# A change to a kernel

A Trainium2 kernel in raw Bass. Each change is traced through the code before it is run; then its result is given, and at the end why.

## The inputs

From the reference program:

~~~python
D_MODEL = 1024
BATCH = 1
SEQ = 1024
DEPTH = 1
N_HEADS_ATTN = 8
N_KV_GROUPS = 2
HEADS_PER_GROUP = N_HEADS_ATTN // N_KV_GROUPS
HEAD_DIM = 64
ATTN_WIDTH = N_HEADS_ATTN * HEAD_DIM
KV_WIDTH = N_KV_GROUPS * HEAD_DIM
CMP_BLOCK = 32
CMP_STRIDE = 16
CMP_HIDDEN = 2 * HEAD_DIM
SEL_BLOCK = 64
N_SEL = 16
WINDOW = 512
SEL_QCHUNK = 32
WIN_QBLOCK = 128
ROPE_THETA = 10000.0
FORCE_SCORE = 1.0e4
MASK_VALUE = -1.0e30
SSM_WIDTH = 256
SSM_GROUP = 16
SSM_GROUPS = SSM_WIDTH // SSM_GROUP
SSM_STATE = 64
DT_MIN = 0.001
DT_MAX = 0.1
NORM_EPS = 1e-6
N_BRANCHES = 2
IN_SPLITS = (ATTN_WIDTH, 6 * KV_WIDTH, 3 * N_HEADS_ATTN, ATTN_WIDTH,
             SSM_WIDTH, SSM_WIDTH, N_BRANCHES * D_MODEL)
IN_WIDTH = sum(IN_SPLITS)
IN_OFFSETS = tuple(int(v) for v in np.cumsum(IN_SPLITS)[:-1])
kernel_name = "hybrid_nsa_s5_gated_block"
~~~

The reference program's inputs, by name, type and shape:

~~~text
x: float32 [1, 1024, 1024]
c: float32 [1, 1024]
w_ada: float32 [1, 1024, 3072]
b_ada: float32 [1, 3072]
norm_gain: float32 [1, 1024]
w_in: float32 [1, 1024, 4376]
pe_cmp_k: float32 [1, 32, 64]
w_cmp_k1: float32 [1, 2048, 128]
b_cmp_k1: float32 [1, 128]
w_cmp_k2: float32 [1, 128, 64]
pe_cmp_v: float32 [1, 32, 64]
w_cmp_v1: float32 [1, 2048, 128]
b_cmp_v1: float32 [1, 128]
w_cmp_v2: float32 [1, 128, 64]
lam_re: float32 [1, 16, 64]
lam_im: float32 [1, 16, 64]
log_dt: float32 [1, 16]
b_re: float32 [1, 16, 64, 16]
b_im: float32 [1, 16, 64, 16]
c_re: float32 [1, 16, 16, 64]
c_im: float32 [1, 16, 16, 64]
d_skip: float32 [1, 256]
w_glu: float32 [1, 256, 512]
w_proj_attn: float32 [1, 512, 1024]
w_proj_ssm: float32 [1, 256, 1024]
w_out: float32 [1, 1024, 1024]
final_gain: float32 [1024]
~~~

## The kernel

This version passes the check below. Parts that the changes do not touch are left out, as marked.

~~~python
import math
import numpy as np
import concourse.bass as bass
from concourse import mybir
P = 128
SEQ = 1024
D_MODEL = 1024
KT = D_MODEL // P
ST = SEQ // P
HALF = 512
NC_HALF = SEQ // HALF
HEADS, GROUPS, HD = 8, 2, 64
HPG = HEADS // GROUPS
CMP_BLOCK, CMP_STRIDE = 32, 16
NCMP = (SEQ - CMP_BLOCK) // CMP_STRIDE + 1
PAIRS = CMP_BLOCK // 2
CMP_HIDDEN = 2 * HD
WIN_TILES = 512 // P
EPS = 1e-6
MASK = -1.0e30
MAX_FLOOR = -1.0e29
TINY = 1.0e-30
SG, SC, SS = 16, 16, 64
SW = SG * SC
SSM_T = SG // 2
CH = 8
NCH = SEQ // CH
IN_W = 4376
COL_Q, COL_KV, COL_GATE, COL_U, COL_ZS, COL_MA, COL_MS = 0, 512, 1280, 1816, 2072, 2328, 3352
NGATE = 3 * HEADS
ROUND = 1.5 * 2.0 ** 23
TWO_PI_1, TWO_PI_2, TWO_PI_3 = 6.28125, 0.0019350051879882812, 3.019915981956753e-07
SIN_2PI = 6.2831845
VW = HD + 2
PROWS = 56
CHUNKS = [(COL_U, 256), (COL_ZS, 256), (COL_Q, 256), (COL_Q + 256, 256), (COL_KV, 256),
          (COL_GATE, 280), (COL_GATE + 280, 256), (COL_KV + 256, 256), (COL_KV + 512, 256)]
U_, ZS_, Q0_, Q1_, KC_, Z0_, Z1_, KS_, KW_ = range(9)
CW = 280
R_H = 16544
R_K = R_H + 65536
R_V = R_K + 32768
R_Q = R_V + 8448
R_Z = R_Q + 16384
R_O = R_Z + 16384
R_W = R_O + 8192
R_C = R_W + 5 * CW * 4 * KT
# ... lines 48 to 69 left out
    def __init__(self, eng, sem):
        self.eng, self.sem, self.n = eng, sem, 0
    def mark(self, ins):
        self.n += 1
        ins.then_inc(self.sem, 1)
    def wait(self):
        self.eng.wait_ge(self.sem, self.n)
    def link(self, ins):
        self.mark(ins)
        self.wait()
# ... lines 80 to 94 left out
LAG = 3
# ... lines 96 to 126 left out
        parts = [[("ND", n, 0), ("ND", n, 1)] for n in norm]
# ... lines 128 to 140 left out
def build(nc, x, c, w_ada, b_ada, norm_gain, w_in, pe_cmp_k, w_cmp_k1, b_cmp_k1, w_cmp_k2,
# ... lines 142 to 144 left out
    F, R, B = mybir.dt.float32, mybir.dt.float32r, mybir.dt.bfloat16
    ALU, ACT, AX = mybir.AluOpType, mybir.ActivationFunctionType, mybir.AxisListType
    def at(name, shape, dt, offset):
        return nc.alloc_sbuf_tensor_at(name, shape, dt, offset=offset)
    def f(ap):
        return ap.bitcast(F)
    ada = at("ada", [P, KT, 2048], F, R_H)
    ht_hi = at("ht_hi", [P, KT, SEQ], R, R_H)
    ht_lo = at("ht_lo", [P, KT, SEQ], R, R_H + 32768)
    xs = at("xs", [P, ST, D_MODEL], F, R_K)
    xt = at("xt", [P, KT, SEQ], F, R_Q)
# ... lines 156 to 163 left out
    whi = [at(f"whi{s}", [P, KT, CW], R, R_W + KT * CW * 4 * (1 + s)) for s in range(2)]
    wlo = [at(f"wlo{s}", [P, KT, CW], R, R_W + KT * CW * 4 * (3 + s)) for s in range(2)]
# ... lines 166 to 168 left out
    def const(name, shape, dt, size=4):
        n = size * int(np.prod(shape[1:]))
        t = at(name, shape, dt, top[0])
        top[0] += (n + 31) // 32 * 32
        return t
# ... lines 174 to 193 left out
    modc = const("modc", [P, 2 * KT], F)
    g1 = const("g1", [P, KT], F)
# ... lines 196 to 219 left out
    gt = [at(f"gt{r}", [P, SSM_T, P], F, R_K + 9216 + 4096 * r) for r in range(2)]
    toep = at("toep", [P, SG, P], F, R_K + 17408)
    b_r = at("b_r", [P, SSM_T, NCH], F, R_K + 25600)
    gs = [at(f"gs{r}", [P, SSM_T, CH, SC], F, R_K + 17408 + 4096 * r) for r in range(2)]
    klag = at("klag", [SC, SG, CH * SC], F, R_Z)
    b_i = at("b_i", [P, SSM_T, NCH], F, R_Z)
    zi = at("zi", [P, SSM_T, NCH], F, R_Z + 4096)
    zr = at("zr", [P, SSM_T, NCH], F, R_K + 9216)
    utok = at("utok", [P, SG, CH, SC], F, R_Q)
    ut = at("ut", [P, SG, NCH], F, R_Z + 8192)
    ecos = at("ecos", [P, SSM_T, NCH], F, R_V)
    esin = at("esin", [P, SSM_T, NCH], F, R_V + 4096)
    etmp = at("etmp", [P, SSM_T, NCH], F, R_Q + 8192)
    etmp2 = at("etmp2", [P, SSM_T, NCH], F, R_Q + 12288)
    ytok = at("ytok", [P, CH, SW], F, R_V)
    yt = at("yt", [P, 2, SEQ], F, R_Z)
# ... lines 236 to 252 left out
    NPT = 4
# ... lines 254 to 259 left out
    NW = 12
# ... lines 261 to 284 left out
    bank = [nc.alloc_psum_tensor(f"bank{i}", [P, HALF], F) for i in range(2)]
    slc_max = nc.alloc_psum_tensor("slc_max", [P, SEQ], F)
    win_max = nc.alloc_psum_tensor("win_max", [P, SEQ], F)
    bank += [slc_max[:, 0:HALF], slc_max[:, HALF:SEQ], win_max[:, 0:HALF], win_max[:, HALF:SEQ]]
    bank += [nc.alloc_psum_tensor(f"bank{i}", [P, HALF], F) for i in (6, 7)]
    bank = [b[:, :] for b in bank]
    def max_no(h, i):
        return ST * h + i
    def other_max(h, i):
        return slc_max if h == 0 and i % 2 else win_max
    names = {}
    def sem(name):
        names[name] = nc.alloc_semaphore(name)
        return names[name]
    units, plan, b7_after = attention_plan()
    NU = len(units)
# ... lines 301 to 307 left out
    s_xtr, s_mod = sem("s_xtr"), sem("s_mod")
    s_h32, s_hhi, s_hlo = sem("s_h32"), sem("s_hhi"), sem("s_hlo")
    s_whi, s_wlo = sem("s_whi"), sem("s_wlo")
    s_unit = sem("s_unit")
    s_evd, s_eva = sem("s_evd"), sem("s_eva")
    s_tr, s_trf = sem("s_tr"), sem("s_trf")
    s_ch_d, s_ch_a, s_ch_p = sem("s_ch_d"), sem("s_ch_a"), sem("s_ch_p")
    s_masks = sem("s_masks")
    s_one = {}
    def once(name):
        if name not in s_one:
            s_one[name] = sem("s_" + name)
        return s_one[name]
    unit_list = [(w, i) for w in range(9) for i in range(4 if w == ZS_ else ST)]
    unit_no = {u: n for n, u in enumerate(unit_list)}
    reads_d = {U_: False, ZS_: False, Q0_: True, Q1_: True, KC_: True, Z0_: True, Z1_: False,
               KS_: True, KW_: True}
    reads_a = {U_: True, ZS_: True, Q0_: False, Q1_: False, KC_: True, Z0_: True, Z1_: True,
               KS_: False, KW_: False}
    def read_count(table, n):
        return sum(1 for w, _ in unit_list[:n] if table[w])
    def unit_bank(n):
        w, i = unit_list[n]
        if w == U_:
            return bank[i // 2][:, (i % 2) * 256:(i % 2) * 256 + 256]
        return bank[4 + (n - ST) % 4]
    FILLS = (["gt"] * 4 + ["klag"] * 4 + ["ut"] * 4 + ["bu"] * 4 + ["y"] * 4 + ["yt"] * 4
             + ["kc"] * 8 + ["ks"] * 8 + ["q"] * 2 + ["kw"] * 8)
    EARLY = ST + 2
    first = {}
    for n, name in enumerate(FILLS):
        first.setdefault(name, n)
    def key_fill(m):
        return first["ks"] + m if m < ST else first["kw"] + m - ST
    C_RE, C_IM = c_re[0], c_im[0]
    with nc.Block() as block:
        @block.sync
        def _(sp):
            def load_ada(k):
                sp.dma_start(ada[:, k, :], w_ada[0, P * k:P * k + P, 0:2048]).then_inc(s_blk[k], 16)
            def load_x(i):
                sp.dma_start(xs[:, i, :], x[0, P * i:P * i + P, :]).then_inc(s_x[i], 16)
            w_view = w_in[0].rearrange("(k p) n -> p k n", p=P)
            def load_w(w):
                c0, n = CHUNKS[w]
                sp.dma_start(wraw[:, :, 0:n], w_view[:, :, c0:c0 + n]).then_inc(s_raw, 16)
# ... lines 354 to 365 left out
            sp.dma_start(aug[:, :], t_aug).then_inc(s_small, 16)
            for w in range(len(CHUNKS)):
                if w >= 1:
                    sp.wait_ge(s_whi, w)
                    sp.wait_ge(s_wlo, w)
                    load_w(w)
                if w == Q1_:
                    sp.wait_ge(once("lags"), 1)
                    for i in range(CH):
                        sp.dma_start(toep[SC * i:SC * i + SC, :, SC * i:CH * SC], klag[:, :, 0:(CH - i) * SC])\
                          .then_inc(once("toep"), 16)
                    sp.wait_ge(s_tr, first["bu"] + 4)
                    sp.dma_start(wglu[:, :, :], w_glu[0].rearrange("(k p) n -> p k n", p=P))\
                      .then_inc(once("wglu"), 16)
                if w == Z1_:
                    sp.wait_ge(once("gluo"), 4)
                    for r, (a, b, pe) in enumerate(((w_cmp_k1, w_cmp_k2, pe_cmp_k),
                                                    (w_cmp_v1, w_cmp_v2, pe_cmp_v))):
                        sp.dma_start(w1[r][:, :, :], a[0].rearrange("(m p) n -> p m n", p=P))\
                          .then_inc(once("cmpw"), 16)
                    sp.wait_ge(s_tr, first["kc"] + 8)
                    for r, (b, pe, b1) in enumerate(((w_cmp_k2, pe_cmp_k, b_cmp_k1),
                                                     (w_cmp_v2, pe_cmp_v, b_cmp_v1))):
                        sp.dma_start(w2[r][:, :], b[0]).then_inc(once("cmpw"), 16)
                        sp.dma_start(pec[r][:, :], pe[0].rearrange("(m l) d -> (l d) m", l=2),
                                     allow_slow_non_contiguous=True).then_inc(once("cmpw"), 16)
                        sp.dma_start(b1c[r][:, :], b1[0].rearrange("(p a) -> p a", a=1),
                                     allow_slow_non_contiguous=True).then_inc(once("cmpw"), 16)
            def slot_parts(n):
                nb, kind = divmod(n, 2)
                gate = COL_MA if kind == 0 else COL_MS
                proj = w_proj_attn if kind == 0 else w_proj_ssm
                kp = 4 if kind == 0 else 2
                return nb, gate, proj, kp
# ... lines 400 to 436 left out
        def _(pool):
            ch = Chain(pool, s_ch_p)
            def tt(o, a, b, op):
                return nc.gpsimd.tensor_tensor(o, a, b, op)
            nc.gpsimd.memset(onesq[:, :], 1.0).then_inc(once("vc0"), 1)
            nc.gpsimd.memset(f(vchi[:, :, :]), 0.0).then_inc(once("vc0"), 1)
            nc.gpsimd.memset(f(vclo[:, :, :]), 0.0).then_inc(once("vc0"), 1)
            sl = dict(allow_slow_non_contiguous=True)
            pool.dma_start(ramp[:, :], t_ramp.to_broadcast([P, 160])).then_inc(s_ssmp, 16)
            for gp in range(2):
                half = slice(SS * gp, SS * gp + SS)
                for dst, src in ((bb[0], b_re), (bb[1], b_im)):
                    pool.dma_start(dst[half, :, :], src[0].rearrange("(t g) s c -> g s t c", g=2)[gp], **sl)\
                        .then_inc(s_ssmp, 16)
            pool.dma_start(dcol[:, :], d_skip[0].rearrange("(g c) -> c g", g=SG), **sl).then_inc(s_ssmp, 16)
            for r, src in enumerate((C_RE, C_IM)):
                for t in range(SSM_T):
# ... lines 454 to 467 left out
            J = [P, SSM_T, 9]
# ... lines 469 to 487 left out
            ch.link(tt(ci, ai, lr, ALU.mult))
            ch.link(tt(ta, nr, li, ALU.mult))
            tt(ci, ci, ta, ALU.subtract).then_inc(once("den"), 1)
            pool.wait_ge(once("rden"), 1)
            ch.link(tt(cr, cr, tc, ALU.mult))
            ch.link(tt(ci, ci, tc, ALU.mult))
            S3 = [P, SSM_T, SC]
            crb, cib = cr.unsqueeze(2).to_broadcast(S3), ci.unsqueeze(2).to_broadcast(S3)
            tmp3 = at("tmp3", S3, F, R_V + 5824)[:, :, :]
            for r, (a, b, op) in enumerate(((0, 1, ALU.subtract), (1, 0, ALU.add))):
                ch.link(tt(bbar[r][:, :, :], crb, bb[a][:, :, :], ALU.mult))
                ch.link(tt(tmp3, cib, bb[b][:, :, :], ALU.mult))
                ch.link(tt(bbar[r][:, :, :], bbar[r][:, :, :], tmp3, op))
            G4 = [P, SSM_T, CH, SC]
            def pw_rev(q):
                return pw[:, q, :, 7::-1].unsqueeze(3).to_broadcast(G4)
            def bb4(q):
                return bbar[q][:, :, :].unsqueeze(2).to_broadcast(G4)
            pool.wait_ge(s_xtr, 16)
            gtmp = b_r[:, :, :].rearrange("p t (j c) -> p t j c", c=SC)
            for r, (a, b, op) in enumerate(((0, 1, ALU.subtract), (1, 0, ALU.add))):
                ch.link(tt(gs[r][:, :, :, :], pw_rev(4), bb4(a), ALU.mult))
                ch.link(tt(gtmp, pw_rev(5), bb4(b), ALU.mult))
                tt(gs[r][:, :, :, :], gs[r][:, :, :, :], gtmp, op).then_inc(once("gs"), 1)
                pool.wait_ge(once("gs"), r + 1)
# ... lines 513 to 515 left out
            def pw9(q):
                return pw[:, q, :, :].unsqueeze(3).to_broadcast(C4)
            def ct4(q):
                return ct[q][:, :, :].unsqueeze(2).to_broadcast(C4)
            ch.link(tt(cp[0][:, :, :, :], pw9(4), ct4(0), ALU.mult))
            ch.link(tt(ctmp[:, :, :, :], pw9(5), ct4(1), ALU.mult))
            ch.link(tt(cp[0][:, :, :, :], cp[0][:, :, :, :], ctmp[:, :, :, :], ALU.subtract))
            ch.link(tt(cp[1][:, :, :, :], pw9(5), ct4(0), ALU.mult))
            ch.link(tt(ctmp[:, :, :, :], pw9(4), ct4(1), ALU.mult))
            ch.link(tt(cp[1][:, :, :, :], cp[1][:, :, :, :], ctmp[:, :, :, :], ALU.add))
            nc.gpsimd.tensor_scalar(cp[1][:, :, :, :], cp[1][:, :, :, :], -1.0, None, ALU.mult)\
                .then_inc(once("cp"), 1)
            pool.wait_ge(s_tr, first["gt"] + 4)
            ch.link(nc.gpsimd.memset(toep[:, :, :], 0.0))
            ch.link(nc.gpsimd.tensor_copy(tb, pw[:, 1, :, 8]))
            ch.link(nc.gpsimd.tensor_copy(ta, pw[:, 0, :, 8]))
            E3 = [P, SSM_T, NCH]
            pool.wait_ge(s_hlo, KT)
            ch.link(tt(etmp[:, :, :], ta.unsqueeze(2).to_broadcast(E3),
                       ramp[:, 0:NCH].unsqueeze(1).to_broadcast(E3), ALU.mult))
            ch.link(nc.gpsimd.tensor_scalar(etmp2[:, :, :], etmp[:, :, :], ROUND, -ROUND, ALU.add, ALU.add))
            tt(etmp[:, :, :], etmp[:, :, :], etmp2[:, :, :], ALU.subtract).then_inc(once("eang"), 1)
            pool.wait_ge(once("eang"), 1)
            pool.wait_ge(s_trf, first["klag"] + 4)
            dtmp = at("dtmp", [SC, SG, SC], F, R_K + 30208)
            ch.link(tt(dtmp[:, :, :], ident[0:SC, 0:SC].unsqueeze(1).to_broadcast([SC, SG, SC]),
                       dcol[:, :].unsqueeze(2).to_broadcast([SC, SG, SC]), ALU.mult))
            tt(klag[:, :, 0:SC], klag[:, :, 0:SC], dtmp[:, :, :], ALU.add).then_inc(once("lags"), 1)
            pool.wait_ge(once("lags"), 1)
            pool.wait_ge(once("efn"), 2)
            ch.link(tt(ecos[:, :, :], ecos[:, :, :], ecos[:, :, :], ALU.mult))
            nc.gpsimd.tensor_scalar(ecos[:, :, :], ecos[:, :, :], -2.0, 1.0, ALU.mult, ALU.add)\
                .then_inc(once("ecos"), 1)
            def split_w(w):
                n = CHUNKS[w][1]
                pool.wait_ge(s_whi, w + 1)
                tt(wlo[w % 2][:, :, 0:n], wraw[:, :, 0:n], f(whi[w % 2][:, :, 0:n]), ALU.subtract).then_inc(s_wlo, 1)
            split_w(4)
            split_w(5)
# ... lines 555 to 569 left out
            for step in [("PQ", 0)] + plan:
                if step[0] == "PQ":
# ... lines 572 to 576 left out
                    pool.wait_ge(once("qhi"), step[1] + 1)
                    nc.gpsimd.tensor_copy(qc1[:, :, 1, :], f(qc1[:, :, 0, :])).then_inc(once("qdup"), 1)
                elif step[0] == "S" and units[step[1] % NU][0] == 0:
                    e = step[1]
# ... lines 581 to 625 left out
        def _(act):
            ch = Chain(act, s_ch_a)
            def a(o, i, fn=ACT.Copy, **kw):
                return nc.scalar.activation(o, i, fn, **kw)
# ... lines 630 to 648 left out
            for cc in range(NC_HALF):
                for k in range(0, KT, 2):
                    n = KT * cc + k
                    act.wait_ge(s_xtr, n + 1)
                    a(xt[:, k, cc * HALF:(cc + 1) * HALF], bank[4 + n % 4]).then_inc(once("xta"), 1)
            act.wait_ge(once("pw_arg"), 1)
            a(pw[:, 1, :, :], pw[:, 1, :, :], ACT.Exp).then_inc(once("pw_fn"), 1)
            a(pw[:, 2, :, :], pw[:, 0, :, :], ACT.Sin, scale=SIN_2PI / 2).then_inc(once("pw_fn"), 1)
            a(pw[:, 3, :, :], pw[:, 0, :, :], ACT.Sin, scale=SIN_2PI).then_inc(once("pw_fn"), 1)
            def split_w(w):
                n = CHUNKS[w][1]
                act.wait_ge(s_raw, 16 * (w + 1))
                if w >= 2:
                    act.wait_ge(s_unit, unit_no[(w - 1, 0)])
                a(whi[w % 2][:, :, 0:n], wraw[:, :, 0:n]).then_inc(s_whi, 1)
            split_w(0)
            act.wait_ge(s_mod, 1)
            a(mrow[:, :], bank[0]).then_inc(once("mrow"), 1)
            for r in range(2):
                act.wait_ge(once("ctr"), 1)
                a(ct[r][:, :, :], bank[4][:, P * r:P * r + P].rearrange("p (t c) -> p t c", t=SSM_T))\
                    .then_inc(once("ctev"), 1)
            def fill(n):
                act.wait_ge(s_tr, n + 1)
                return bank[n % 2]
            for k in range(KT):
                act.wait_ge(s_h32, k + 1)
                a(ht_hi[:, k, :], xt[:, k, :]).then_inc(s_hhi, 1)
            split_w(1)
            for i in range(ST):
                act.wait_ge(s_unit, ST)
                if i == 0:
                    act.wait_ge(s_hlo, KT)
                a(utok[:, :, i, :], unit_bank(i).rearrange("p (g c) -> p g c", g=SG)).then_inc(s_eva, 1)
            split_w(2)
            for i in range(4):
                nb, cc = divmod(i, 2)
                n = unit_no[(ZS_, i)]
                act.wait_ge(s_unit, n + 1)
                if i == 0:
                    act.wait_ge(s_masks, 3)
                a(so[:, nb, cc * HALF:(cc + 1) * HALF], unit_bank(n), ACT.Silu).then_inc(s_eva, 1)
            for q in range(4):
                r, th = divmod(q, 2)
                bk = fill(first["gt"] + q)
                a(gt[r][:, 4 * th:4 * th + 4, :], bk.rearrange("p (t s) -> p t s", t=4)).then_inc(s_trf, 1)
            split_w(3)
            kl = klag[:, :, :].rearrange("p (t g) s -> p g t s", g=2)
            for q in range(4):
                gp, th = divmod(q, 2)
                bk = fill(first["klag"] + q)
                a(kl[:, gp, 4 * th:4 * th + 4, :], bk[0:SC, :].rearrange("p (t s) -> p t s", t=4)).then_inc(s_trf, 1)
            for q in range(4):
                bk = fill(first["ut"] + q)
                a(ut[:, 4 * q:4 * q + 4, :], bk.rearrange("p (g s) -> p g s", g=4)).then_inc(s_trf, 1)
            act.wait_ge(once("eang"), 1)
            a(ecos[:, :, :], etmp[:, :, :], ACT.Sin, scale=SIN_2PI / 2).then_inc(once("efn"), 1)
            a(esin[:, :, :], etmp[:, :, :], ACT.Sin, scale=SIN_2PI).then_inc(once("efn"), 1)
            for q in range(4):
                r, th = divmod(q, 2)
                bk = fill(first["bu"] + q)
                dst = (b_r, b_i)[r]
                if q == 2:
                    act.wait_ge(once("toep"), 16 * CH)
                a(dst[:, 4 * th:4 * th + 4, 1:NCH], bk.rearrange("p (t s) -> p t s", t=4)[:, :, 0:NCH - 1])\
                    .then_inc(s_trf, 1)
            split_w(4)
            for q in range(4):
# ... lines 717 to 720 left out
                yv = ytok[:, :, :].rearrange("p j (t g c) -> p g t j c", g=2, c=SC)
                a(yv[:, gp, 4 * th:4 * th + 4, :, :], bk.rearrange("p (t j c) -> p t j c", t=4, c=SC)).then_inc(s_trf, 1)
            split_w(5)
            for q in range(4):
                ctile, jh = divmod(q, 2)
                bk = fill(first["yt"] + q)
                if q == 0:
                    act.wait_ge(s_trf, first["y"] + 4)
                a(yt[:, ctile, :].rearrange("p (n j) -> p j n", j=CH)[:, 4 * jh:4 * jh + 4, :],
                  bk.rearrange("p (j n) -> p j n", j=4), ACT.Gelu_apprx_tanh).then_inc(s_trf, 1)
            def kc_values(i):
                n = unit_no[(KC_, i)]
                act.wait_ge(s_evd, read_count(reads_d, n + 1))
                if i >= 4:
                    act.wait_ge(s_tr, first["kc"] + 4)
                src = unit_bank(n)[:, P:2 * P].rearrange("p (g d) -> p g d", g=GROUPS)
                a(catc[i % 4][:, 1, :, :, :], src.unsqueeze(2).to_broadcast([P, GROUPS, 2, HD])).then_inc(s_eva, 1)
            def token_rows(hf):
                for q in range(4):
                    bk = fill(first["kc"] + 4 * hf + q)
                    r, g = divmod(q, 2)
                    a(t2[0:HD, r, g, hf * HALF:(hf + 1) * HALF], bk[0:HD, :]).then_inc(once("t2a"), 1)
            for i in range(4):
                kc_values(i)
# ... lines 745 to 753 left out
            for w in (Z0_, Z1_):
                for i in range(ST):
# ... lines 756 to 759 left out
                    n = unit_no[(w, i)]
                    act.wait_ge(s_unit, n + 1)
                    if w == Z0_:
                        act.wait_ge(s_evd, read_count(reads_d, n + 1))
# ... lines 764 to 766 left out
                    c0 = 0 if w == Z0_ else 256
                    a(zs[:, i, c0:c0 + 256], unit_bank(n)[:, o:o + 256], ACT.Silu).then_inc(s_eva, 1)
                if w == Z0_:
                    split_w(7)
# ... lines 771 to 779 left out
            def attention_step(step):
                if step[0] == "PQ":
                    h = step[1]
                    if h == 0:
                        act.wait_ge(s_unit, unit_no[(KW_, 0)])
                        act.wait_ge(once("qrot"), 2 * ST)
                    if h == 1:
                        act.wait_ge(s_tr, first["q"] + 2)
                    if h >= 2:
                        act.wait_ge(once("qt"), 2 * h - 2)
# ... lines 790 to 818 left out
            for m in range(2 * ST + 1):
                if m < 2 * ST:
# ... lines 821 to 823 left out
                    if m >= 2:
                        act.wait_ge(s_tr, key_fill(m - 2) + 1)
                    a(kcat[m % 2][:, :, 0, :], rt1[:, 0:P].rearrange("p (g d) -> p g d", g=GROUPS))\
                        .then_inc(once("khi"), 1)
                if m == ST + 1:
                    for hf in range(2):
                        bk = fill(first["q"] + hf)
                        act.wait_ge(s_trf, first["q"] + hf)
                        a(q1[0][:, hf * HALF:(hf + 1) * HALF], bk).then_inc(s_trf, 1)
                if m >= 1:
                    b, i = divmod(m - 1, ST)
# ... lines 835 to 839 left out
            def split_d(n):
                rows = KT + (4 if n % 2 == 0 else 2)
                act.wait_ge(once(f"draw{n % 2}"), 32 * (n // 2 + 1))
                if n >= 2:
                    act.wait_ge(once("dgate"), 2 * (n - 1))
                    act.wait_ge(once("dproj"), 2 * (n - 1))
                a(dhi[n % 2][:, 0:rows, :], draw[n % 2][:, 0:rows, :]).then_inc(once("dhi"), 1)
# ... lines 847 to 887 left out
        def _(dve):
            ch = Chain(dve, s_ch_d)
            V = nc.vector
            def tt(o, a, b, op):
                return V.tensor_tensor(o, a, b, op)
# ... lines 893 to 906 left out
            for b in range(2):
                for k in range(1, KT, 2):
                    n = KT * b + k
                    dve.wait_ge(s_xtr, n + 1)
                    V.tensor_copy(xt[:, k, b * HALF:(b + 1) * HALF], bank[4 + n % 4]).then_inc(once("xtd"), 1)
            dve.wait_ge(s_id, 16)
            V.tensor_copy(identb[:, :], ident[:, :]).then_inc(once("identb"), 1)
            dve.wait_ge(once("den"), 1)
            V.reciprocal(sm[:, 9, :], sm[:, 8, :]).then_inc(once("rden"), 1)
            dve.wait_ge(s_whi, 1)
            tt(wlo[0][:, :, 0:256], wraw[:, :, 0:256], f(whi[0][:, :, 0:256]), ALU.subtract).then_inc(s_wlo, 1)
            dve.wait_ge(once("pcol"), 1)
            dve.wait_ge(once("mcol"), 1)
            mcol = bank[5].rearrange("p (q r) -> p r q", q=4)[:, ::32, :]
            ch.link(tt(modc[:, :].rearrange("p (b q) -> p b q", b=4), mcol,
                       bcol.rearrange("p (b q) -> p b q", b=4), ALU.add))
            ch.link(V.scalar_tensor_tensor(out=g1[:, :], in0=modc[:, KT:2 * KT], scalar=1.0, in1=gcol,
                                           op0=ALU.add, op1=ALU.mult))
            dve.wait_ge(once("xta"), 8)
            def h_lo(k):
                dve.wait_ge(s_hhi, k + 1)
                tt(ht_lo[:, k, :], xt[:, k, :], f(ht_hi[:, k, :]), ALU.subtract).then_inc(s_hlo, 1)
            def split_w(w):
                n = CHUNKS[w][1]
                dve.wait_ge(s_whi, w + 1)
                tt(wlo[w % 2][:, :, 0:n], wraw[:, :, 0:n], f(whi[w % 2][:, :, 0:n]), ALU.subtract).then_inc(s_wlo, 1)
            for k in range(KT):
                V.tensor_scalar(xt[:, k, :], xt[:, k, :], g1[:, k:k + 1], modc[:, k:k + 1], ALU.mult, ALU.add)\
                    .then_inc(s_h32, 1)
                if k >= 1:
                    h_lo(k - 1)
            h_lo(KT - 1)
            split_w(1)
            dve.wait_ge(s_small, 16 * 5)
            V.tensor_copy(maskb[:, :, :], mload[:, :, :]).then_inc(s_masks, 1)
            V.tensor_copy(cmpq[:, :, :], cqload[:, :, :]).then_inc(s_masks, 1)
            V.tensor_copy(cmpt[:, :], ctload[:, :]).then_inc(s_masks, 1)
            split_w(2)
            split_w(3)
            def rotate(src, i, width, last_read=True):
                hn = width // HD
                v = src[:, 0:width].rearrange("p (h a d) -> p h a d", h=hn, a=2)
                a1 = rt1[:, 0:width].rearrange("p (h a d) -> p h a d", h=hn, a=2)
                a2 = rt2[:, 0:width].rearrange("p (h a d) -> p h a d", h=hn, a=2)
                shp = [P, hn, 2, HD // 2]
                cv = rope[:, i, 0, :].rearrange("p (a d) -> p a d", a=2).unsqueeze(1).to_broadcast(shp)
                sv = rope[:, i, 1, :].rearrange("p (a d) -> p a d", a=2).unsqueeze(1).to_broadcast(shp)
                ch.mark(tt(a1, v, cv, ALU.mult))
                ins = tt(a2, v[:, :, ::-1, :], sv, ALU.mult)
                if last_read:
                    ins.then_inc(s_evd, 1)
                else:
                    ch.mark(ins)
            def q_chunk(w, between=iter(())):
                for _ in range(8):
                    next(between, None)
                for i in range(ST):
                    n = unit_no[(w, i)]
                    dve.wait_ge(s_unit, n + 1)
                    if w == Q0_ and i == 0:
                        dve.wait_ge(s_tr, first["ut"] + 4)
                    if w == Q1_ and i == 0:
                        dve.wait_ge(once("efn"), 2)
                    if (w, i) != (Q0_, 0):
                        dve.wait_ge(once("qrot"), ST * (w - Q0_) + i)
                    rotate(unit_bank(n), i, 256)
                    dve.wait_ge(s_evd, read_count(reads_d, n + 1))
# ... lines 974 to 1002 left out
            q_chunk(Q0_)
            dve.wait_ge(s_trf, first["bu"] + 4)
            dve.wait_ge(once("ecos"), 1)
            q_chunk(Q1_, states())
            def kc_keys(i):
                n = unit_no[(KC_, i)]
                dve.wait_ge(s_unit, n + 1)
                if i == 0:
                    dve.wait_ge(s_trf, first["yt"] + 4)
                if i >= 1:
                    dve.wait_ge(once("kcat"), i)
# ... lines 1014 to 1017 left out
                if i >= 4:
                    dve.wait_ge(s_tr, first["kc"] + 4)
                shp = [P, GROUPS, 2, HD]
                ch.wait()
# ... lines 1022 to 1025 left out
            def next_rows(hf):
                for q in range(4):
                    fl = first["kc"] + 4 * hf + q
                    r, g = divmod(q, 2)
                    dve.wait_ge(s_tr, fl + 1)
                    dve.wait_ge(once("t2a"), 4 * hf + q + 1)
                    lo = hf * HALF
                    s0 = 1 if hf == 0 else 0
                    V.tensor_copy(t2[HD:P, r, g, lo + s0 - 1:lo + HALF - 1], bank[fl % 2][HD:P, s0:HALF])\
                        .then_inc(s_trf, 1)
            for i in range(4):
                kc_keys(i)
# ... lines 1038 to 1046 left out
            for i in range(ST):
                if i == 3:
                    next_rows(1)
                n = unit_no[(Z0_, i)]
                dve.wait_ge(s_unit, n + 1)
                V.tensor_copy(gates[:, i, :], unit_bank(n)[:, 0:NGATE]).then_inc(s_evd, 1)
            for r in range(2):
                dve.wait_ge(once("pe"), 2)
# ... lines 1055 to 1082 left out
            def weights_low(e):
                br, n = units[e % NU][0], units[e % NU][4] - units[e % NU][3]
                w, wh = pt[e % NPT], phi[e % NPT]
                if br == 0:
                    return
                dve.wait_ge(once("exp"), 2 * e + 2)
                tt(plo[e % NPT][:, 0:n], w[:, 0:n], f(wh[:, 0:n]), ALU.subtract).then_inc(once("plo"), 1)
# ... lines 1090 to 1162 left out
            def key_rows(m):
                b, i = divmod(m, ST)
                fl = key_fill(m)
                dve.wait_ge(s_tr, fl + 1)
                dve.wait_ge(once("k1"), m + 1)
                V.tensor_copy(k2[b][0:HD, :, P * i:P * i + P],
                              bank[fl % 2][0:HD, 0:2 * P].rearrange("p (g s) -> p g s", g=GROUPS))\
                    .then_inc(s_trf, 1)
# ... lines 1171 to 1201 left out
            def split_d(n):
                rows = KT + (4 if n % 2 == 0 else 2)
                dve.wait_ge(once("dhi"), n + 1)
                tt(dlo[n % 2][:, 0:rows, :], draw[n % 2][:, 0:rows, :], f(dhi[n % 2][:, 0:rows, :]), ALU.subtract)\
                    .then_inc(once("dlo"), 1)
# ... lines 1207 to 1237 left out
            def split_m(i):
                dve.wait_ge(once("mhi"), i + 1)
                tt(mlo[i % 2][:, :, :], mt[:, :, P * i:P * i + P], f(mhi[i % 2][:, :, :]), ALU.subtract)\
                    .then_inc(once("mlo"), 1)
            for k in range(KT):
                dve.wait_ge(once("ohi"), k + 1)
                tt(olo[:, k, :], oraw[:, k, :], f(ohi[:, k, :]), ALU.subtract).then_inc(once("olo"), 1)
                if k == 0:
                    split_m(0)
# ... lines 1247 to 1274 left out
        def _(pe):
            T = nc.tensor
            def mm(o, l, r, start, stop, **kw):
                return T.matmul(o, l, r, start=start, stop=stop, **kw)
            def tr(o, i, rows=P):
                return T.transpose(o, i, ident[0:rows, 0:rows])
            def three(o, parts, start=True, stop=True, **kw):
                n = 3 * len(parts)
                m = 0
                for lh, ll, rh, rl in parts:
                    for l, r in ((lh, rh), (lh, rl), (ll, rh)):
                        ins = mm(o, l, r, start and m == 0, stop and m == n - 1, **kw)
                        m += 1
                return ins
            def ada_mm(k):
                pe.wait_ge(s_blk[k], 16)
                for j in range(4):
                    ins = mm(bank[0][32 * j:32 * j + 32, :], scol[:, k, :], ada[:, k, j * HALF:(j + 1) * HALF],
                             k == 0, k == KT - 1)
                return ins
            pe.wait_ge(s_id, 16)
            pe.wait_ge(s_prow, 16 * 6)
            pe.wait_ge(once("dtx"), 1)
            tr(bank[3][:, 0:PROWS], prow[0:PROWS, :], PROWS).then_inc(once("ptr"), 1)
            for n in range(16):
                cc, k = divmod(n, KT)
# ... lines 1301 to 1307 left out
                for q in range(4):
                    ins = tr(bank[4 + n % 4][:, P * q:P * q + P], xs[:, 4 * cc + q, P * k:P * k + P])
                ins.then_inc(s_xtr, 1)
            pe.wait_ge(s_silu, 1)
            for k in range(KT):
# ... lines 1313 to 1320 left out
            pe.wait_ge(once("mrow"), 1)
            for q in range(4):
                ins = tr(bank[5][:, P * q:P * q + P], mrow[:, P * q:P * q + P])
            ins.then_inc(once("mcol"), 1)
            def bank_free(n):
                m = n - 4
                if m < ST:
                    return
                if read_count(reads_d, m + 1):
                    pe.wait_ge(s_evd, read_count(reads_d, m + 1))
                pe.wait_ge(s_eva, read_count(reads_a, m + 1))
            def fill_free(n):
                if n >= 2:
                    pe.wait_ge(s_trf, n - 1)
            pe.wait_ge(s_whi, 1)
            pe.wait_ge(s_wlo, 1)
            for k in range(KT):
                pe.wait_ge(s_hlo, k + 1)
                for j in range(ST):
                    tok = slice(j, SEQ, CH)
                    parts = ((ht_hi, whi[0]), (ht_hi, wlo[0]), (ht_lo, whi[0]))
                    for m, (l, r) in enumerate(parts):
                        ins = mm(unit_bank(j), l[:, k, tok], r[:, k, 0:256],
                                 k == 0 and m == 0 and j % 2 == 0, k == KT - 1 and m == 2,
                                 skip_group_check=True)
            ins.then_inc(s_unit, ST)
            def project(w, tiles=range(ST)):
                pe.wait_ge(s_whi, w + 1)
                pe.wait_ge(s_wlo, w + 1)
                wh, wl = whi[w % 2], wlo[w % 2]
                for i in tiles:
                    n = unit_no[(w, i)]
                    bank_free(n)
                    if w == ZS_:
                        nb, cc = divmod(i, 2)
                        cs, ts = slice(P * nb, P * nb + P), slice(cc * HALF, (cc + 1) * HALF)
                        ins = three(unit_bank(n), [(wh[:, k, cs], wl[:, k, cs], ht_hi[:, k, ts], ht_lo[:, k, ts])
                                                   for k in range(KT)])
                    else:
                        width, ts = CHUNKS[w][1], slice(P * i, P * i + P)
                        ins = three(unit_bank(n)[:, 0:width],
                                    [(ht_hi[:, k, ts], ht_lo[:, k, ts], wh[:, k, 0:width], wl[:, k, 0:width])
                                     for k in range(KT)])
                    ins.then_inc(s_unit, 1)
            project(ZS_, range(4))
            pe.wait_ge(once("gs"), 2)
            pe.wait_ge(s_eva, ST)
            for q in range(4):
                r, th = divmod(q, 2)
                n = first["gt"] + q
                fill_free(n)
                for t in range(4):
                    ins = tr(bank[n % 2][:, P * t:P * t + P],
                             gs[r][:, 4 * th + t, :, :].rearrange("p j c -> p (j c)"))
                ins.then_inc(s_tr, 1)
            pe.wait_ge(once("cp"), 1)
            for q in range(4):
# ... lines 1378 to 1381 left out
                for m in range(4):
                    t = 4 * th + m
                    for r in range(2):
                        ins = mm(bank[n % 2][0:SC, P * m:P * m + P], bbar[r][s, t, :],
                                 cp[r][s, t, 0:CH, :].rearrange("p j c -> p (j c)"), r == 0, r == 1)
                ins.then_inc(s_tr, 1)
            for q in range(4):
                n = first["ut"] + q
                fill_free(n)
                for m in range(4):
                    ins = tr(bank[n % 2][:, P * m:P * m + P],
                             utok[:, 4 * q + m, :, :].rearrange("p j c -> p (j c)"))
                ins.then_inc(s_tr, 1)
            project(Q0_)
            pe.wait_ge(s_trf, first["ut"] + 4)
            for q in range(4):
                r, th = divmod(q, 2)
                n = first["bu"] + q
                fill_free(n)
                for m in range(4):
                    t = 4 * th + m
                    for gp in range(2):
                        ins = mm(bank[n % 2][SS * gp:SS * gp + SS, P * m:P * m + P],
                                 gt[r][:, t, SS * gp:SS * gp + SS], ut[:, 2 * t + gp, :], True, True)
                ins.then_inc(s_tr, 1)
            project(Q1_)
            pe.wait_ge(once("rot"), 1)
            pe.wait_ge(once("toep"), 16 * CH)
            for q in range(4):
                n = first["y"] + q
# ... lines 1412 to 1414 left out
                for m in range(4):
# ... lines 1416 to 1420 left out
                    ins = mm(o, ut[:, g, :], toep[:, g, :], False, True)
                ins.then_inc(s_tr, 1)
            project(KC_, range(4))
            pe.wait_ge(s_trf, first["y"] + 4)
            for q in range(4):
                ctile, jh = divmod(q, 2)
                n = first["yt"] + q
                fill_free(n)
                for m in range(4):
                    ins = tr(bank[n % 2][:, P * m:P * m + P], ytok[:, 4 * jh + m, P * ctile:P * ctile + P])
                ins.then_inc(s_tr, 1)
            project(KC_, range(4, ST))
            pe.wait_ge(once("wglu"), 16)
            pe.wait_ge(s_trf, first["yt"] + 4)
            for n in range(4):
                nb, cc = divmod(n, 2)
# ... lines 1437 to 1446 left out
            for hf in range(2):
                pe.wait_ge(once("kcat"), 4 * (hf + 1))
                pe.wait_ge(s_eva, read_count(reads_a, unit_no[(KC_, 4 * hf + 3)] + 1))
                for q in range(4):
                    r, g = divmod(q, 2)
# ... lines 1452 to 1454 left out
                    for m in range(4):
                        ins = tr(bank[n % 2][:, P * m:P * m + P],
                                 catc[m][:, r, g, :, :].rearrange("p a d -> p (a d)"))
                    ins.then_inc(s_tr, 1)
                project(Z0_, range(3) if hf == 0 else range(3, ST))
            pe.wait_ge(once("cmpw"), 16 * 8)
            pe.wait_ge(s_trf, first["kc"] + 8)
            for r in range(2):
                o = bank[r][:, 0:GROUPS * NCMP].rearrange("p (g n) -> p g n", g=GROUPS)
# ... lines 1464 to 1473 left out
            mm(bank[2][:, 2:2 + GROUPS * NCMP], w2d[:, :, :].rearrange("p a d -> p (a d)"), hid[0][:, :],
               True, True).then_inc(once("kcps"), 1)
            pe.wait_ge(once("hidev"), 2)
            for r0 in (0, HD):
# ... lines 1478 to 1671 left out
                    def project_part():
                        for cc in range(NC_HALF):
                            m = 2 * n + cc
                            ts = slice(cc * HALF, (cc + 1) * HALF)
                            if m >= 4:
                                pe.wait_ge(once("dmul"), m - 3)
                            three(bank[2 * (m % 4) + 1],
                                  [(wh[:, KT + k, :], wl[:, KT + k, :], bh[:, k, ts], bl[:, k, ts])
                                   for k in range(kp)]).then_inc(once("dproj"), 1)
                    def gate_part():
                        for cc in range(NC_HALF):
                            m = 2 * n + cc
                            ts = slice(cc * HALF, (cc + 1) * HALF)
                            three(bank[2 * (m % 4)],
                                  [(wh[:, k, :], wl[:, k, :], ht_hi[:, k, ts], ht_lo[:, k, ts])
                                   for k in range(KT)]).then_inc(once("dgate"), 1)
# ... lines 1688 to 1720 left out
_INS = ["x", "c", "w_ada", "b_ada", "norm_gain", "w_in", "pe_cmp_k", "w_cmp_k1", "b_cmp_k1", "w_cmp_k2",
        "pe_cmp_v", "w_cmp_v1", "b_cmp_v1", "w_cmp_v2", "lam_re", "lam_im", "log_dt", "b_re", "b_im",
        "c_re", "c_im", "d_skip", "w_glu", "w_proj_attn", "w_proj_ssm", "w_out", "final_gain"]
def kernel(**inputs):
# ... lines 1725 to 1728 left out
    for name, a in list(((n, inputs[n]) for n in _INS)) + list(shape_tables().items()):
        a = np.ascontiguousarray(a)
        arrays[f"in_{name}"] = a
        args[name] = nc.dram_tensor(f"in_{name}", a.shape, mybir.dt.from_np(a.dtype), kind="ExternalInput").ap()
    out = nc.dram_tensor("out", (1, SEQ, D_MODEL), mybir.dt.float32, kind="ExternalOutput").ap()
# ... lines 1734 to 1737 left out
~~~

## The check

Each version is built for the chip and then run in the instruction-level simulator with its race detector on. The run must end, and the outputs must be finite and agree with the reference within bounds. A version can fail by a data race, a semaphore race, a deadlock, NaN or inf, wrong values, a read of memory that it has not written, or a refusal by the build. The simulator fills memory that was never written with NaN and refuses most reads of bytes that still belong to an earlier tile.

## Change 1, to the kernel above

~~~diff
--- before.py
+++ after.py
@@ -225,7 +225,7 @@
     b_i = at("b_i", [P, SSM_T, NCH], F, R_Z)
     zi = at("zi", [P, SSM_T, NCH], F, R_Z + 4096)
     zr = at("zr", [P, SSM_T, NCH], F, R_K + 9216)
-    utok = at("utok", [P, SG, CH, SC], F, R_Q)
+    ur = at("ur", [P, 2, CH, NCH], F, R_Q)
     ut = at("ut", [P, SG, NCH], F, R_Z + 8192)
     ecos = at("ecos", [P, SSM_T, NCH], F, R_V)
     esin = at("esin", [P, SSM_T, NCH], F, R_V + 4096)
@@ -318,20 +318,24 @@
         if name not in s_one:
             s_one[name] = sem("s_" + name)
         return s_one[name]
-    unit_list = [(w, i) for w in range(9) for i in range(4 if w == ZS_ else ST)]
+    UU = 4
+    unit_list = [(w, i) for w in range(9) for i in range(4 if w in (U_, ZS_) else ST)]
     unit_no = {u: n for n, u in enumerate(unit_list)}
     reads_d = {U_: False, ZS_: False, Q0_: True, Q1_: True, KC_: True, Z0_: True, Z1_: False,
                KS_: True, KW_: True}
     reads_a = {U_: True, ZS_: True, Q0_: False, Q1_: False, KC_: True, Z0_: True, Z1_: True,
                KS_: False, KW_: False}
+    NH = KT + 1
+    def h_parts(k):
+        return [slice(0, HALF), slice(HALF, SEQ)] if k == 0 else [slice(0, SEQ)]
     def read_count(table, n):
         return sum(1 for w, _ in unit_list[:n] if table[w])
     def unit_bank(n):
         w, i = unit_list[n]
         if w == U_:
-            return bank[i // 2][:, (i % 2) * 256:(i % 2) * 256 + 256]
-        return bank[4 + (n - ST) % 4]
-    FILLS = (["gt"] * 4 + ["klag"] * 4 + ["ut"] * 4 + ["bu"] * 4 + ["y"] * 4 + ["yt"] * 4
+            return bank[i]
+        return bank[4 + (n - UU) % 4]
+    FILLS = (["gt"] * 4 + ["klag"] * 4 + ["bu"] * 4 + ["y"] * 4 + ["yt"] * 4
              + ["kc"] * 8 + ["ks"] * 8 + ["q"] * 2 + ["kw"] * 8)
     EARLY = ST + 2
     first = {}
@@ -340,6 +344,7 @@
     def key_fill(m):
         return first["ks"] + m if m < ST else first["kw"] + m - ST
     C_RE, C_IM = c_re[0], c_im[0]
+    ud = nc.dram_tensor("ud", (SW, CH, NCH), F, kind="Internal").ap()
     with nc.Block() as block:
         @block.sync
         def _(sp):
@@ -369,6 +374,14 @@
                     sp.wait_ge(s_whi, w)
                     sp.wait_ge(s_wlo, w)
                     load_w(w)
+                if w == Q0_:
+                    for ct_ in range(2):
+                        sp.wait_ge(s_eva, 2 * (ct_ + 1))
+                        sp.dma_start(ud[P * ct_:P * ct_ + P], ur[:, ct_, :, :]).then_inc(once("uw"), 16)
+                    sp.wait_ge(once("uw"), 32)
+                    for j in range(CH):
+                        sp.dma_start(ut[SC * j:SC * j + SC, :, :], ud.rearrange("(g c) j n -> j c g n", c=SC)[j])\
+                          .then_inc(once("ut"), 16)
                 if w == Q1_:
                     sp.wait_ge(once("lags"), 1)
                     for i in range(CH):
@@ -491,6 +504,7 @@
             pool.wait_ge(once("rden"), 1)
             ch.link(tt(cr, cr, tc, ALU.mult))
             ch.link(tt(ci, ci, tc, ALU.mult))
+            pool.wait_ge(s_hlo, NH)
             S3 = [P, SSM_T, SC]
             crb, cib = cr.unsqueeze(2).to_broadcast(S3), ci.unsqueeze(2).to_broadcast(S3)
             tmp3 = at("tmp3", S3, F, R_V + 5824)[:, :, :]
@@ -503,7 +517,6 @@
                 return pw[:, q, :, 7::-1].unsqueeze(3).to_broadcast(G4)
             def bb4(q):
                 return bbar[q][:, :, :].unsqueeze(2).to_broadcast(G4)
-            pool.wait_ge(s_xtr, 16)
             gtmp = b_r[:, :, :].rearrange("p t (j c) -> p t j c", c=SC)
             for r, (a, b, op) in enumerate(((0, 1, ALU.subtract), (1, 0, ALU.add))):
                 ch.link(tt(gs[r][:, :, :, :], pw_rev(4), bb4(a), ALU.mult))
@@ -525,17 +538,16 @@
             ch.link(tt(cp[1][:, :, :, :], cp[1][:, :, :, :], ctmp[:, :, :, :], ALU.add))
             nc.gpsimd.tensor_scalar(cp[1][:, :, :, :], cp[1][:, :, :, :], -1.0, None, ALU.mult)\
                 .then_inc(once("cp"), 1)
-            pool.wait_ge(s_tr, first["gt"] + 4)
-            ch.link(nc.gpsimd.memset(toep[:, :, :], 0.0))
             ch.link(nc.gpsimd.tensor_copy(tb, pw[:, 1, :, 8]))
             ch.link(nc.gpsimd.tensor_copy(ta, pw[:, 0, :, 8]))
             E3 = [P, SSM_T, NCH]
-            pool.wait_ge(s_hlo, KT)
             ch.link(tt(etmp[:, :, :], ta.unsqueeze(2).to_broadcast(E3),
                        ramp[:, 0:NCH].unsqueeze(1).to_broadcast(E3), ALU.mult))
             ch.link(nc.gpsimd.tensor_scalar(etmp2[:, :, :], etmp[:, :, :], ROUND, -ROUND, ALU.add, ALU.add))
             tt(etmp[:, :, :], etmp[:, :, :], etmp2[:, :, :], ALU.subtract).then_inc(once("eang"), 1)
             pool.wait_ge(once("eang"), 1)
+            pool.wait_ge(s_tr, first["gt"] + 4)
+            ch.link(nc.gpsimd.memset(toep[:, :, :], 0.0))
             pool.wait_ge(s_trf, first["klag"] + 4)
             dtmp = at("dtmp", [SC, SG, SC], F, R_K + 30208)
             ch.link(tt(dtmp[:, :, :], ident[0:SC, 0:SC].unsqueeze(1).to_broadcast([SC, SG, SC]),
@@ -672,14 +684,17 @@
                 act.wait_ge(s_tr, n + 1)
                 return bank[n % 2]
             for k in range(KT):
-                act.wait_ge(s_h32, k + 1)
-                a(ht_hi[:, k, :], xt[:, k, :]).then_inc(s_hhi, 1)
+                for m, cols in enumerate(h_parts(k)):
+                    act.wait_ge(s_h32, m + 1 if k == 0 else k + 2)
+                    a(ht_hi[:, k, cols], xt[:, k, cols]).then_inc(s_hhi, 1)
             split_w(1)
-            for i in range(ST):
-                act.wait_ge(s_unit, ST)
+            for i in range(UU):
+                ct_, cc = divmod(i, 2)
+                act.wait_ge(s_unit, UU)
                 if i == 0:
-                    act.wait_ge(s_hlo, KT)
-                a(utok[:, :, i, :], unit_bank(i).rearrange("p (g c) -> p g c", g=SG)).then_inc(s_eva, 1)
+                    act.wait_ge(s_hlo, NH)
+                a(ur[:, ct_, :, 64 * cc:64 * cc + 64], unit_bank(i).rearrange("p (n j) -> p j n", j=CH))\
+                    .then_inc(s_eva, 1)
             split_w(2)
             for i in range(4):
                 nb, cc = divmod(i, 2)
@@ -698,9 +713,6 @@
                 gp, th = divmod(q, 2)
                 bk = fill(first["klag"] + q)
                 a(kl[:, gp, 4 * th:4 * th + 4, :], bk[0:SC, :].rearrange("p (t s) -> p t s", t=4)).then_inc(s_trf, 1)
-            for q in range(4):
-                bk = fill(first["ut"] + q)
-                a(ut[:, 4 * q:4 * q + 4, :], bk.rearrange("p (g s) -> p g s", g=4)).then_inc(s_trf, 1)
             act.wait_ge(once("eang"), 1)
             a(ecos[:, :, :], etmp[:, :, :], ACT.Sin, scale=SIN_2PI / 2).then_inc(once("efn"), 1)
             a(esin[:, :, :], etmp[:, :, :], ACT.Sin, scale=SIN_2PI).then_inc(once("efn"), 1)
@@ -924,15 +936,17 @@
                                            op0=ALU.add, op1=ALU.mult))
             dve.wait_ge(once("xta"), 8)
             def h_lo(k):
-                dve.wait_ge(s_hhi, k + 1)
-                tt(ht_lo[:, k, :], xt[:, k, :], f(ht_hi[:, k, :]), ALU.subtract).then_inc(s_hlo, 1)
+                for m, cols in enumerate(h_parts(k)):
+                    dve.wait_ge(s_hhi, m + 1 if k == 0 else k + 2)
+                    tt(ht_lo[:, k, cols], xt[:, k, cols], f(ht_hi[:, k, cols]), ALU.subtract).then_inc(s_hlo, 1)
             def split_w(w):
                 n = CHUNKS[w][1]
                 dve.wait_ge(s_whi, w + 1)
                 tt(wlo[w % 2][:, :, 0:n], wraw[:, :, 0:n], f(whi[w % 2][:, :, 0:n]), ALU.subtract).then_inc(s_wlo, 1)
             for k in range(KT):
-                V.tensor_scalar(xt[:, k, :], xt[:, k, :], g1[:, k:k + 1], modc[:, k:k + 1], ALU.mult, ALU.add)\
-                    .then_inc(s_h32, 1)
+                for cols in h_parts(k):
+                    V.tensor_scalar(xt[:, k, cols], xt[:, k, cols], g1[:, k:k + 1], modc[:, k:k + 1], ALU.mult, ALU.add)\
+                        .then_inc(s_h32, 1)
                 if k >= 1:
                     h_lo(k - 1)
             h_lo(KT - 1)
@@ -964,7 +978,7 @@
                     n = unit_no[(w, i)]
                     dve.wait_ge(s_unit, n + 1)
                     if w == Q0_ and i == 0:
-                        dve.wait_ge(s_tr, first["ut"] + 4)
+                        dve.wait_ge(once("uw"), 32)
                     if w == Q1_ and i == 0:
                         dve.wait_ge(once("efn"), 2)
                     if (w, i) != (Q0_, 0):
@@ -1324,7 +1338,7 @@
             ins.then_inc(once("mcol"), 1)
             def bank_free(n):
                 m = n - 4
-                if m < ST:
+                if m < UU:
                     return
                 if read_count(reads_d, m + 1):
                     pe.wait_ge(s_evd, read_count(reads_d, m + 1))
@@ -1335,15 +1349,16 @@
             pe.wait_ge(s_whi, 1)
             pe.wait_ge(s_wlo, 1)
             for k in range(KT):
-                pe.wait_ge(s_hlo, k + 1)
-                for j in range(ST):
-                    tok = slice(j, SEQ, CH)
-                    parts = ((ht_hi, whi[0]), (ht_hi, wlo[0]), (ht_lo, whi[0]))
+                pe.wait_ge(s_hlo, 1 if k == 0 else k + 2)
+                for i in (0, 2, 1, 3):
+                    ct_, cc = divmod(i, 2)
+                    if k == 0 and i == 1:
+                        pe.wait_ge(s_hlo, 2)
+                    cs, ts = slice(P * ct_, P * ct_ + P), slice(cc * HALF, (cc + 1) * HALF)
+                    parts = ((whi[0], ht_hi), (whi[0], ht_lo), (wlo[0], ht_hi))
                     for m, (l, r) in enumerate(parts):
-                        ins = mm(unit_bank(j), l[:, k, tok], r[:, k, 0:256],
-                                 k == 0 and m == 0 and j % 2 == 0, k == KT - 1 and m == 2,
-                                 skip_group_check=True)
-            ins.then_inc(s_unit, ST)
+                        ins = mm(unit_bank(i), l[:, k, cs], r[:, k, ts], k == 0 and m == 0, k == KT - 1 and m == 2)
+            ins.then_inc(s_unit, UU)
             def project(w, tiles=range(ST)):
                 pe.wait_ge(s_whi, w + 1)
                 pe.wait_ge(s_wlo, w + 1)
@@ -1363,8 +1378,9 @@
                                      for k in range(KT)])
                     ins.then_inc(s_unit, 1)
             project(ZS_, range(4))
+            project(Q0_)
             pe.wait_ge(once("gs"), 2)
-            pe.wait_ge(s_eva, ST)
+            pe.wait_ge(s_eva, UU)
             for q in range(4):
                 r, th = divmod(q, 2)
                 n = first["gt"] + q
@@ -1385,15 +1401,7 @@
                         ins = mm(bank[n % 2][0:SC, P * m:P * m + P], bbar[r][s, t, :],
                                  cp[r][s, t, 0:CH, :].rearrange("p j c -> p (j c)"), r == 0, r == 1)
                 ins.then_inc(s_tr, 1)
-            for q in range(4):
-                n = first["ut"] + q
-                fill_free(n)
-                for m in range(4):
-                    ins = tr(bank[n % 2][:, P * m:P * m + P],
-                             utok[:, 4 * q + m, :, :].rearrange("p j c -> p (j c)"))
-                ins.then_inc(s_tr, 1)
-            project(Q0_)
-            pe.wait_ge(s_trf, first["ut"] + 4)
+            pe.wait_ge(once("ut"), 16 * CH)
             for q in range(4):
                 r, th = divmod(q, 2)
                 n = first["bu"] + q
~~~

### Trace

1. Inventory, in diff order.
 - `utok` becomes `ur` [P,2,8,128] at R_Q.
 - `UU = 4` sets four U units. `NH = 9`, `h_parts`, `unit_bank`, and `FILLS` without "ut" are changed to match. A DRAM tensor `ud` is added.
 - SP at `w == Q0_`: two stores on `uw`, then eight loads into `ut` on semaphore `ut`.
 - Pool: a wait on `s_hlo` 9 is added before the bbar work. The waits on `s_xtr` 16 and `s_hlo` KT go. The toep memset moves after `eang`.
 - ACT: `ht_hi` is written in parts, `ur` is evacuated, and the ut fills are removed.
 - DVE: parts for `s_h32` and `s_hlo`. The Q0 guard becomes `uw` 32.
 - PE: `bank_free` threshold, the U matmuls swapped to channel-major, `project(Q0_)` moved ahead of the gt fills, ut transposes removed, and a wait on `ut` 128.

2. Addresses of `ur` and `ut`. `ur` is 2·8·128·4 = 8192 bytes, the size of `utok`. `xt` is 32768 bytes from R_Q and so also covers R_Z, including `ut` at R_Z+8192 (`xt` rows k = 6, 7). Could the new early DMA write of `ut` hit live `xt`? ACT waits `s_hlo` 9 before its first `ur` write, `s_eva` rises after that, and the stores and then the loads follow. All nine `h_lo` pieces are finished by then, so `xt` is dead.

3. Layout of `ut`. Old: `ut[(j c), g, n]` = u at token 8n+j, channel 16g+c. New: unit i = 2·ct_+cc holds channels 128·ct_+p over tokens 512·cc onwards. Column 8n'+j goes to `ur[p, ct_, j, 64cc+n']`, hence n = 64cc+n'. For i = 3, column 511 gives j = 7, n = 64+63 = 127. `ud` row 128·ct_+p is the channel, and "(g c) j n -> j c g n" indexed by j yields [16,16,128], matching `ut[16j:16j+16]`. The values agree.

4. DMA ordering. The stores wait `s_eva` 2 and 4, which only ACT raises, in its order. The loads wait `uw` 32, the complete sum of two DMAs. PE waits `ut` 128 = 8·16, again the complete sum. The Trainium skill's DMA page says that only the full increment shows the data landed; both waits use full totals, so the DRAM round trip is ordered.

5. Split counters. DVE raises `s_h32` 1, 2 for k = 0, 3 for k = 1, and 9 for k = 7. ACT waits m+1 or k+2: 1, 2, 3, ..., 9. `h_lo` uses the same numbers on `s_hhi`. PE waits 1 at k = 0 and runs i = 0 and 2 (columns 0:512). It waits 2 before i = 1 and 3, then 3 at k = 1, 6 at k = 4 and 9 at k = 7. Each read half has been produced.

6. U matmuls. Output is [128,512] fp32, 2 KiB, one whole bank, with one start per bank 0 to 3 at k = 0, m = 0. Before, two units shared a bank under one start; now each group has its own bank, so no start clears another group's bits. Final increment is `UU`, giving `s_unit` 4 = `unit_no[(ZS_, 0)]`. That matches the ACT wait in `split_w(2)`, so `whi[0]` is no longer read when it is replaced.

7. Pool moves. Is the dropped `s_xtr` 16 still covered, given that `gs` lies over `xs`? DVE waits `s_xtr` up to 16 (n = 15) before any `h_lo`, and Pool waits `s_hlo` 9 before `gs`. It is covered. The toep memset still follows `s_tr` 4, so the PE reads of `gs` are over. The earlier `eang` releases ACT's Sin work only after ACT passes its klag fills, so writes at R_V still follow the PE reads of `bbar`.

8. PE order around the moved projection is now `project(ZS_, range(4))`, `project(Q0_)`, wait `gs` 2, wait `s_eva` 4, gt fills. Q0 units are n = 8 to 15 in banks 4 + (n−4)%4: 4, 5, 6, 7, then 4 again. `bank_free(8)` has m = 4, no DVE count, and needs `s_eva` 5. n = 11 has m = 7 and needs `s_eva` 8. ACT supplies these from its U and ZS evacuations.

9. n = 12, the fifth Q0 tile: m = 8, `read_count(reads_d, 9)` = 1, since unit 8 is Q0. PE executes `pe.wait_ge(s_evd, 1)`. Can DVE deliver that? The first printed `s_evd` increment is in `rotate`, reached from `q_chunk(Q0_)`.

10. DVE order before `q_chunk(Q0_)`: `split_w(1)`, the mask copies, `split_w(2)`, `split_w(3)`. The last starts with `dve.wait_ge(s_whi, w + 1)`, which is `s_whi` 4. The diff leaves this call in place. So DVE needs ACT's fourth weight split before any rotation.

11. ACT order: `split_w(0)`, `split_w(1)`, U evacuation, `split_w(2)`, ZS evacuation. `s_whi` is then 3. Next come four gt evacuations through `fill(first["gt"] + q)`, whose first wait is `s_tr` 1, and only afterwards `split_w(3)`. `s_tr` 1 comes from the first gt fill on PE, which now stands behind all of `project(Q0_)`.

12. Does another path break the loop? SP's `load_w(3)` needs only `s_whi` 3 and `s_wlo` 3, so the raw weights arrive, but ACT cannot reach the split. Pool raises none of `s_evd`, `s_tr` or the fourth `s_whi`; its `split_w(4)` is later and waits `s_whi` 5. The left-out body of `q_chunk` is never entered. The ring is closed: PE waits `s_evd` 1 from DVE, DVE waits `s_whi` 4 from ACT, ACT waits `s_tr` 1 from PE. In the previous order PE issued the gt fills before Q0, so ACT reached `split_w(3)` and no ring existed.

13. Remaining places. Dropping four fills keeps the fill parity, and `s_trf` counts stay in ACT order: gt 4, klag 8, bu 12. The DVE guard `uw` 32 protects `ur` from what Q0 writes over it. The location of the rotation buffers is in left-out lines and is not guessed at.

14. Weighing. Data layout, part counters and DMA waits close. The ring of steps 9 to 12 depends only on program order and counts, so it is met on every schedule, after four Q0 tiles and before any output. The forecast is a run that stops with PE, DVE and ACT waiting on each other.

Verdict before the run: it deadlocks (chance of passing: 3 in 100).

### Result

The version deadlocked.

~~~text
DeadlockException: Deadlock detected!
simulate(): machine quiescent with 11 timeline(s) still parked — deadlock:
  Core 0: PE waits for DVE, DVE waits for ACT, ACT waits for PE.
  Core 0: PE is stuck at I-5226 (EventSemaphore, just before kernel.py:1292): s_evd (Sem135) is 0 and must be >= 1. DVE I-2695 (TensorTensor, kernel.py:904) would add 1, but comes 3 instructions after I-2691, where DVE is stuck; 47 more instructions would add to it.
  Core 0: DVE is stuck at I-2691 (TensorTensor, kernel.py:904): s_whi (Sem132) is 3 and must be >= 4. ACT I-1067 (Activation, kernel.py:641) would add 1, but comes 5 instructions after I-1058, where ACT is stuck; 5 more instructions would add to it.
  Core 0: ACT is stuck at I-1058 (Activation, kernel.py:641): s_tr (Sem137) is 0 and must be >= 1. PE I-5334 (Matmult, kernel.py:1294) would add 1, but comes 104 instructions after I-5226, where PE is stuck; 45 more instructions would add to it.
  Core 0: SP is stuck at I-259 (DMACopy, kernel.py:388): s_lags (Sem145) is 0 and must be >= 1. PL I-553 
~~~

## Trying a fix

Steps 9 to 12 found this ring: PE at `s_evd` 0 of 1, DVE at `s_whi` 3 of 4, ACT at `s_tr` 0 of 1. ACT's `split_w(3)` needs no gt fill, so moving it ahead of those evacuations keeps PE's new order.

~~~diff
--- before.py
+++ after.py
@@ -704,9 +704,9 @@
                     act.wait_ge(s_masks, 3)
                 a(so[:, nb, cc * HALF:(cc + 1) * HALF], unit_bank(n), ACT.Silu).then_inc(s_eva, 1)
+            split_w(3)
             for q in range(4):
                 r, th = divmod(q, 2)
                 bk = fill(first["gt"] + q)
                 a(gt[r][:, 4 * th:4 * th + 4, :], bk.rearrange("p (t s) -> p t s", t=4)).then_inc(s_trf, 1)
-            split_w(3)
             kl = klag[:, :, :].rearrange("p (t g) s -> p g t s", g=2)
             for q in range(4):
~~~

The moved split waits `s_raw` 64, which SP reaches from `s_eva` 4, `s_whi` 3 and `s_wlo` 3, and `s_unit` 8, after which ZS no longer reads `whi[1]`. DVE then passes `s_whi` 4 and supplies `s_evd`. The remaining risk is that Q0 rotations now run before the gt fills, and their scratch buffers are placed in left-out lines; an overlap there would show as a race. A pass is the likelier outcome. Chance of passing: 77 in 100.

The patched version passed the check.

The run confirms that ACT's move opens the ring and shows no race over the earlier Q0 rotations, in the simulator only, since the patched version was not run on a chip. It cures the fault and keeps `project(Q0_)` early. It gives up having ACT's gt evacuations ahead of that split. Moving DVE's `split_w(3)` behind `q_chunk(Q0_)` would open the ring too by the printed counts (not run); that rests on the left-out part of `q_chunk`, where nothing printed shows who raises `qrot`.

## Why change 1 failed

The rule is in the code: each queue meets its waits in program order, so a ring of counts, each raised only behind another queue's blocked wait, never opens. Before the change, PE's gt fills stood ahead of `project(Q0_)` and protected ACT's and DVE's order. A chip would hang too; the Trainium skill's page on debugging hangs lists unsatisfiable waits as a cause.

The trace in hindsight. The forecast of a deadlock was right, and steps 8 to 12 decided it. The message shows SP past the Q1_ weight load, as step 12's load path allows, though that step's "needs only" omits the waits for `s_eva` 4 and `uw` 32 that stand earlier in SP's queue; both are met. Step 7's remark that R_V writes follow PE's reads of `bbar` presumes where `bbar` lies, which is left out; step 13 likewise leaves open the rotation buffers. The pass of the patched version, which keeps the new `ut` path and split counters, supports steps 2 to 6 in the simulator only.

To carry over. When work is moved earlier in a queue, take each wait inside it, not only the first (here the waits of tiles 8 to 11 are met and that of tile 12 is not). Follow the engine that must meet it back through its queue, and on through the queues that its own waits lead to, to see whether any of them depends on the work that has been overtaken.
